# A change to a kernel

A Trainium2 kernel in raw Bass. Each change is traced through the code before it is run; then its result is given, and at the end why.

## The inputs

From the reference program:

~~~python
D_MODEL = 1024
BATCH = 1
SEQ = 1024
DEPTH = 1
N_META = 16
CHUNK = 128
HGRN_HEADS = 4
HGRN_HEAD_DIM = 128
HGRN_WIDTH = HGRN_HEADS * HGRN_HEAD_DIM
CONV_GROUPS = 4
CONV_WIDTH_CH = 512
CONV_K = 3
MIX_WIDTH = HGRN_WIDTH + CONV_WIDTH_CH
IN_PROJ_WIDTH = 4 * HGRN_WIDTH + 3 * CONV_WIDTH_CH
N_EXPERTS = 64
TOP_K = 8
EXPERT_FF = 256
SHARED_FF = 256
ROUTED_SCALE = 2.5
EXPERT_BLOCK = 128
EPS = 1e-6
kernel_name = 'hymba_hgrn2_shortconv_moe'
_drawn_inputs = setup_inputs
def setup_inputs(seed: int = 0) -> dict:
    key = jax.random.key(seed)
    ks = jax.random.split(key, 20)
    nrm = jax.random.normal
    return {
        'x': nrm(ks[0], (BATCH, SEQ, D_MODEL), jnp.float32),
        'meta_tokens': nrm(ks[1], (N_META, D_MODEL), jnp.float32),
        'norm_mix_g': 1.0 + 0.02 * nrm(ks[2], (DEPTH, D_MODEL), jnp.float32),
        'w_in': nrm(ks[3], (DEPTH, D_MODEL, IN_PROJ_WIDTH), jnp.float32) * D_MODEL ** -0.5,
        'lb_table': 0.5 * nrm(ks[4], (DEPTH + 1, HGRN_WIDTH), jnp.float32),
        'hgrn_norm_g': 1.0 + 0.02 * nrm(ks[5], (DEPTH, HGRN_WIDTH), jnp.float32),
        'conv_w': nrm(ks[6], (DEPTH, CONV_K, CONV_WIDTH_CH), jnp.float32) * CONV_K ** -0.5,
        'conv_norm_g': 1.0 + 0.02 * nrm(ks[7], (DEPTH, CONV_WIDTH_CH), jnp.float32),
        'w_out': nrm(ks[8], (DEPTH, MIX_WIDTH, D_MODEL), jnp.float32) * MIX_WIDTH ** -0.5,
        'norm_ffn_g': 1.0 + 0.02 * nrm(ks[9], (DEPTH, D_MODEL), jnp.float32),
        'w_router': nrm(ks[10], (DEPTH, D_MODEL, N_EXPERTS), jnp.float32) * D_MODEL ** -0.5,
        'router_bias': 0.01 * nrm(ks[11], (DEPTH, N_EXPERTS), jnp.float32),
        'w_gate_e': nrm(ks[12], (DEPTH, N_EXPERTS, D_MODEL, EXPERT_FF), jnp.float32) * D_MODEL ** -0.5,
        'w_up_e': nrm(ks[13], (DEPTH, N_EXPERTS, D_MODEL, EXPERT_FF), jnp.float32) * D_MODEL ** -0.5,
        'w_down_e': nrm(ks[14], (DEPTH, N_EXPERTS, EXPERT_FF, D_MODEL), jnp.float32) * EXPERT_FF ** -0.5,
        'w_gate_s': nrm(ks[15], (DEPTH, D_MODEL, SHARED_FF), jnp.float32) * D_MODEL ** -0.5,
        'w_up_s': nrm(ks[16], (DEPTH, D_MODEL, SHARED_FF), jnp.float32) * D_MODEL ** -0.5,
        'w_down_s': nrm(ks[17], (DEPTH, SHARED_FF, D_MODEL), jnp.float32) * SHARED_FF ** -0.5,
        'norm_final_g': 1.0 + 0.02 * nrm(ks[18], (D_MODEL,), jnp.float32),
    }
def setup_inputs(seed=0):
    import zlib
    import numpy as np
    out = dict(_drawn_inputs(seed))
    spreads = {}
    factors = {}
    for name, (base, spread) in spreads.items():
        noise = np.random.default_rng([zlib.crc32(name.encode()), seed]).standard_normal(out[name].shape)
        drawn = base * np.exp(spread * noise) if base else spread * noise
        out[name] = __import__('jax').numpy.asarray(drawn.astype(out[name].dtype))
    for name, factor in factors.items():
        out[name] = (out[name] * factor).astype(out[name].dtype)
    return out
~~~

## The kernel

This version passes the check below. Parts that the changes do not touch are left out, as marked.

~~~python
import itertools
import concourse.bass as bass
from concourse import mybir
from contextlib import ExitStack
F32 = mybir.dt.float32
F32R = mybir.dt.float32r
I32 = mybir.dt.int32
ALU = mybir.AluOpType
ACT = mybir.ActivationFunctionType
P = 128
D = 1024
KT = D // P
T = 1024
TT = T // P
META = 16
ALL = META + T
HEADS = 4
# ... lines 18 to 22 left out
LEVELS = [64, 32, 16, 8, 4, 2, 1]
CAP = 160
# ... lines 25 to 31 left out
TABLE_ROWS = E_N * CHUNKS + 1
ROUTED_SCALE = 2.5
KEPT = 5
COL_Q, COL_F, COL_I, COL_GB, COL_CV = 0, HW, 2 * HW, 3 * HW, 5 * HW
Z_LOW = -80.0
class Chain:
    def __init__(self, engine, sem):
        self.engine, self.sem, self.base, self.k = engine, sem, 0, 0
    def __call__(self, ins):
        ins.then_inc(self.sem, 1)
        self.k += 1
        self.engine.wait_ge(self.sem, self.base + self.k)
    def enter(self, i, steps):
        self.start = self.base + self.k
        self.steps, self.base, self.k = steps, i * steps + self.start, 0
    def leave(self, turns):
        assert self.k == self.steps, (self.k, self.steps)
        self.base, self.k = self.start + turns * self.steps, 0
def bcast(ap, n):
    return ap.rearrange("p (a o) -> p a o", o=1).to_broadcast([ap.shape[0], ap.shape[1], n])
def shared(nc, tensors):
    with ExitStack() as ctx:
        return [ctx.enter_context(nc.sbuf_tensor(name, shape, F32R)) for name, shape in tensors]
def setup(nc, ctx, ins, K):
    def sb(name, shape, dt=F32):
        return ctx.enter_context(nc.sbuf_tensor(name, shape, dt))
    K.ident = sb("ident", [P, P])
    K.ones = sb("ones", [P, P])
    K.tab = sb("tables", [P, max((3 + RUNS) * ITEMS, 2 * HW)])
    K.idx = K.tab[:, 0:ITEMS].bitcast(I32)
    K.gate = [K.tab[:, (1 + k) * ITEMS:(2 + k) * ITEMS] for k in range(2)]
    K.quart = K.tab[:, 3 * ITEMS:(3 + RUNS) * ITEMS].bitcast(I32)
    K.expert = sb("expert", [1, ITEMS], I32)
    K.pairs = sb("pairs", [1, 1], I32)
    K.eps = sb("eps", [P, 1])
    (K.WF,) = shared(nc, (("wf_parts", [P, 4, D]),))
    K.wi = sb("wi", [P, KT, HW])
    slots = K.wi[:, :, :].rearrange("p t n -> p (t n)")
    K.XQ = [slots[:, i * RUNS * DQ:(i + 1) * RUNS * DQ] for i in (0, 2)]
    K.XS0 = slots[:, RUNS * DQ:2 * RUNS * DQ].rearrange("p (t c) -> p t c", t=KT)
    K.slot = [slots[:, i * D:i * D + D] for i in range(4)]
    (K.WQ,) = shared(nc, (("wq_parts", [P, 12, D]),))
    K.place = sb("place", [P, 2 * 3 * KT * FF])
    K.s_g = [ctx.enter_context(nc.semaphore(f"gathered{i}")) for i in range(2)]
# ... lines 76 to 82 stand in the diff
    def keep(name, shape, dt=F32):
        return ctx_out.enter_context(nc.sbuf_tensor(name, shape, dt))
    (WI0,) = shared(nc, (("wi_high", [P, KT, HW]),))
    K.G = keep("G", [P, HEADS, T])
    (WI1,) = shared(nc, (("wi_low", [P, KT, HW]),))
    K.QO = keep("QO", [P, HEADS, T])
    K.GL, K.QH = (w[:, :, :].rearrange("p t n -> p (t n)").rearrange("p (h t) -> p h t", h=HEADS) for w in (WI0, WI1))
    at = 2 * HEADS * ALL + 2 * D
    K.LO3 = K.WQ[:, :, :].rearrange("p k n -> p (k n)")[:, at:at + D]
    K.V = K.place[:, 0:HEADS * ALL].rearrange("p (c t) -> p c t", t=ALL)
    K.ng = keep("ng", [P, 2, HEADS])
    with ExitStack() as ctx:
        def sb(name, shape, dt=F32):
            return ctx.enter_context(nc.sbuf_tensor(name, shape, dt))
        def ps(name, shape):
            return ctx.enter_context(nc.psum_tensor(name, shape, F32))
        sem = lambda n: ctx.enter_context(nc.semaphore(n))
        VT = sb("VT", [P, TT, HW])
        VM = K.tab[0:META, 0:HW]
        FP = K.G[:, :, :].rearrange("p h t -> p (h t)").rearrange("p (c h t) -> p c h t", c=TT, h=HEADS)
        FM = sb("FM", [P, HEADS, META])
        xt = K.place[:, 0:(TT + 1) * D].rearrange("p (j n) -> p j n", n=D)
        junk = K.place[:, (TT + 1) * D:(TT + 2) * D]
        xs = [K.place[:, (TT + 2 + i) * D:(TT + 3 + i) * D] for i in range(2)]
        (XP,) = shared(nc, (("xn_parts", [P, 2, D]),))
        XN = sb("xn", [P, 2, D])
        xn = [XN[:, i, :].rearrange("p (t n) -> p t n", t=KT) for i in range(2)]
        ss = sb("ss", [P, TT + 1])
        rstd = sb("rstd", [P, TT + 2])
        gmix = sb("gmix", [P, KT])
        wi = K.wi
        spare = wi[:, :, :].rearrange("p t n -> p (t n)")
        WI = (WI0, WI1)
        def chunk(a):
            return a.rearrange("p (t n) -> p t n", t=KT)
        (WLO,) = shared(nc, (("w_low", [P, 2, D]),))
        WB = sb("wbuf", [P, 2, D])
        wbuf = [chunk(WB[:, i, :]) for i in range(2)]
# ... lines 121 to 124 left out
        masks = sb("masks", [P, len(LEVELS), HEADS * 64], mybir.dt.int16)
# ... lines 126 to 140 left out
        lbt = rest[:, 288:288 + 2 * HEADS].rearrange("p (k h) -> p k h", h=HEADS)
        Z, EZ, SG, KK, BB, QS, QE, DK, KE, KTS, VC, ST, SCT = (tile(k, n) for k, n in enumerate(names))
        LF = Z
        DD, WW = ([spare[:, 2 * D + HW * (2 * k + i):2 * D + HW * (2 * k + i + 1)].rearrange("p (h t) -> p h t", h=HEADS)
                   for i in range(2)] for k in range(2))
        blast = sb("blast", [P, HEADS])
        oml, lb = lbw[:, 3, :], lbw[:, 2, :]
        bank = [ps(f"bank{i}", [P, 512]) for i in range(2)]
        bankm = ps("bankm", [P, 512])
        sc = [ps(f"sc{i}", [P, HEADS * P]) for i in range(2)]
        kt_ps, o_ps, st_ps = ps("kt_ps", [P, HEADS, P]), ps("o_ps", [P, HEADS, P]), ps("st_ps", [P, HEADS, P])
        pt = [s[:, :].rearrange("p (a n) -> p a n", a=4) for s in sc] + [kt_ps, o_ps]
        s_x = [sem(f"x_in{j}") for j in range(4)]
        s_m, s_wi = sem("meta_and_gmix_in"), [sem(f"wi_in{i}") for i in range(2)]
        s_c0, s_c = sem("consts_cleared"), sem("consts_set")
        s_ss, s_rt, s_rs = sem("squares_summed"), sem("root"), sem("rstd_ready")
        s_xs, s_tr = sem("x_scaled"), sem("x_transposed")
        s_ev, s_hi, s_lo = sem("xT_stored"), sem("xT_high"), sem("xT_low")
        s_w = [sem(f"w_in{i}") for i in range(4)]
        s_mm, s_out = sem("projected"), sem("projection_stored")
        s_cst0, s_cst = sem("masks_cleared"), sem("masks_set")
        s_d, s_t = sem("dve_steps"), sem("turns")
        s_vec, s_conv = sem("vectors_in"), sem("conv_steps")
        s_lbx, s_lbe = sem("lb_shifted"), sem("lb_exp")
        s_wsh, s_wsl = sem("w_high"), sem("w_low")
        s_pw, s_ph, s_pl = [sem(f"late_w_in{i}") for i in range(2)], sem("late_w_high"), sem("late_w_low")
        s_ps = [sem(f"late_w_stored{i}") for i in range(2)]
        s_ez, s_zz, s_fv, s_lf = sem("exp_z"), sem("z_held"), sem("f_ready"), sem("log_f")
        s_cp = sem("chunk_copied")
        s_blank, s_blanks = sem("blank_rows"), sem("blank_rows_written")
        blank, fill = xs[0], xs[1][:, 0:2 * CAP].rearrange("p (c w) -> p c w", w=2)
        tbl_rows = tbl_d.rearrange("(i c) w -> i (c w)", c=CAP)
        s_ow, s_oh = sem("wo_chunk_in"), sem("wo_chunk_scaled_high")
        s_ol, s_ost = sem("wo_chunk_low"), sem("wo_chunk_stored")
        wo_raw, wo_hi, wo_lo = XN[:, 0, :], XP[:, 1, 0:HW], XP[:, 1, HW:2 * HW]
        s_dd, s_ww0, s_ww, s_s, s_p = sem("decay_logs"), sem("decays"), sem("factors"), sem("scores"), sem("scores_kept")
        s_de, s_ee = sem("end_logs"), sem("end_decays")
# ... lines 178 to 184 stand in the diff
        NI = KT // 2
        FQ = V_GROUPS + 5 * L1
        LATE = 4 * HEADS
        CONV = 22
        CUTS = (0, META + 3 * P, META + 6 * P, ALL)
        BLOCKS = [slice(a, b) for a, b in zip(CUTS, CUTS[1:])]
        AHEAD = (2 * KT, 3 * KT // 2)
# ... lines 192 to 197 stand in the diff
            return META if order[c] == TT else P
        def tokens_of(c):
            return slice(0, META) if order[c] == TT else slice(META + order[c] * P, META + order[c] * P + P)
        @block.sync
        def _(sp):
            def load_x(j):
                if j >= 4:
                    sp.wait_ge(s_x[j - 4], 16)
                sp.dma_start(xt[:, j, :], x[:, j, :]).then_inc(s_x[j % 4], 16)
            load_x(0)
            sp.dma_start(gmix[:, :], ins["norm_mix_g"].rearrange("l (p t) -> p (l t)", t=KT)).then_inc(s_m, 16)
            sp.dma_start(xt[0:META, TT, :], ins["meta_tokens"]).then_inc(s_m, 16)
            for k in range(2):
                sp.dma_start(K.wi[:, 4 * k:4 * k + 4, :], w_in[:, 4 * k:4 * k + 4, COL_I:COL_I + HW]).then_inc(s_wi[k], 16)
            for j in range(1, TT):
                load_x(j)
            for s, col in ((0, COL_F), (1, COL_Q)):
                sp.dma_start(wbuf[s], w_in[:, :, col:col + P]).then_inc(s_w[s], 16)
            sp.dma_start(cw[:, :, :].rearrange("p k h -> p (k h)"), ins["conv_w"].rearrange("l k (h p) -> p (l k h)", p=P),
                         allow_slow_non_contiguous=True).then_inc(s_vec, 16)
            for k, name in enumerate(("hgrn_norm_g", "conv_norm_g")):
                sp.dma_start(K.ng[:, k, :], ins[name].rearrange("l (h p) -> p (l h)", p=P),
                             allow_slow_non_contiguous=True).then_inc(s_vec, 16)
            sp.wait_ge(s_tr, TT + 1)
            sp.dma_start(lbt[:, :, :], ins["lb_table"].rearrange("l (h p) -> p l h", p=P),
                         allow_slow_non_contiguous=True).then_inc(s_vec, 16)
            sp.wait_ge(s_blank, 3)
            for a in range(0, TABLE_ROWS, P):
                n = min(P, TABLE_ROWS - a)
                sp.dma_start(tbl_rows[a:a + n, :], fill[0:n, :, :].rearrange("i c w -> i (c w)")).then_inc(s_blanks, 16)
            for a in range(T, T + CAP, P):
                n = min(P, T + CAP - a)
                sp.dma_start(xn2_d[a:a + n, :], blank[0:n, :]).then_inc(s_blanks, 16)
                sp.dma_start(acc_d[a:a + n, :], blank[0:n, :]).then_inc(s_blanks, 16)
            with sp.Fori(1, L1) as i:
                for s, col in ((0, COL_F), (1, COL_Q)):
                    sp.wait_ge(s_wsl, i * 2 + (NI + s - 1))
# ... lines 235 to 238 left out
            for c in range(HEADS):
# ... lines 240 to 242 left out
                for half in range(2):
                    cols = slice(HW * half, HW * half + HW)
                    sp.wait_ge(s_ol, 2 * c + half + 1)
                    sp.dma_start(K.wo_high_d[:, c, cols], wo_hi.bitcast(F32)).then_inc(s_ost, 16)
                    sp.dma_start(K.wo_low_d[:, c, cols], wo_lo.bitcast(F32)).then_inc(s_ost, 16)
            sp.wait_ge(s_ost, 32 + 64 * HEADS)
        @block.gpsimd
        def _(pool):
# ... lines 251 to 262 left out
            def store_late(h, k):
                pool.wait_ge(s_pl, h * 4 + (k + 1))
                pool.sem_inc(s_t, 1)
                pool.dma_start(parts_d[:, bass.ds(h * 4 + k, 1), :, :], duo[k % 2].rearrange("p (o k) n -> p o k n", o=1)) \
# ... lines 267 to 275 left out
            for l, half in enumerate(LEVELS):
# ... lines 277 to 287 left out
            def load_parts(h, k):
                pool.wait_ge(s_ps[k % 2], 16 * (2 * h + k // 2 + 1))
                if h or k >= 2:
                    pool.wait_ge(s_mm, FQ + 10 * h + (-2, 0, 3, 6)[k])
                to = (K.WF[:, 0:2, :], WLO[:, :, :])[k % 2]
                pool.dma_start(to, parts_d[:, h * 4 + k, :, :]).then_inc(s_w[2 + k % 2], 16)
# ... lines 294 to 299 left out
            pool.sem_inc(s_conv, CONV)
# ... lines 301 to 304 left out
            step = Chain(pool, s_conv)
            step.base = CONV
            for h in range(HEADS):
                stored = FQ + 10 * h
# ... lines 309 to 334 left out
                assert step.k == CONV * (h + 1)
        @block.tensor
        def _(pe):
# ... lines 338 to 350 left out
            def values(j):
# ... lines 352 to 364 left out
                last.then_inc(s_mm, 1)
            def project(s, out, cols, base):
# ... lines 367 to 369 left out
                last.then_inc(s_mm, 1)
# ... lines 371 to 387 left out
            def pieces(hh, r, first, last):
                i = hh * 2 + r
                base = hh * 10 + (FQ + 6 * r)
# ... lines 391 to 393 left out
                for s in range(2):
                    for b, (out, cols) in enumerate(parts):
                        for t in range(KT):
                            if first <= k and (last is None or k < last):
# ... lines 398 to 403 left out
                                if t == KT - 1:
                                    done.then_inc(s_mm, 1)
                                yield max(cols.stop - cols.start, 2 * P)
                            k += 1
            def turn(hh, r, ahead):
                i = hh * 2 + r
                NS = len(LEVELS) + 1
                def level(l):
# ... lines 412 to 417 left out
                    else:
                        half = LEVELS[l - 1]
                        pe.wait_ge(s_ww, i * len(LEVELS) + l)
# ... lines 421 to 427 left out
                if ahead:
# ... lines 429 to 475 left out
        @block.scalar
        def _(act):
# ... lines 478 to 494 left out
            def keep_values(j):
                act.wait_ge(s_mm, j + 1)
# ... lines 497 to 550 left out
            def store(base, k, out, src):
                act.wait_ge(s_mm, base + k)
# ... lines 553 to 571 left out
            def store_f(i, base):
                act.wait_ge(s_mm, base + 1)
                act.sem_inc(s_t, 1)
                last = act.copy(FM[:, bass.ds(i, 1), :], bankm[:, 0:META])
                for b in range(3):
                    src = part_bank(b)[:, META if b == 0 else 0:]
                    first, n = max(CUTS[b] - META, 0) // P, src.shape[1] // P
                    if b:
                        act.wait_ge(s_mm, base + 1 + b)
# ... lines 581 to 600 left out
            base = FQ - 5
# ... lines 602 to 617 left out
            store(FQ, 1, *group(0, 0, 0))
            act.copy(QS[:, :, :], K.QO[:, :, 0:P]).then_inc(s_cp, 1)
            act.wait_ge(s_vec, 64)
            def turn(h, r, ahead):
                i = h * 2 + r
                base = h * 10 + (FQ + 6 * r)
# ... lines 624 to 633 left out
                def decays(l):
                    act.wait_ge(s_dd, i * len(LEVELS) + l + 1)
                    if l >= 2:
                        act.wait_ge(s_s, i * (len(LEVELS) + 1) + l)
                    act.activation(WW[(l + 1) % 2][:, :, :], DD[l % 2][:, :, :], ACT.Exp).then_inc(s_ww0, 1)
                act.wait_ge(s_oev, i + 1)
# ... lines 640 to 651 left out
                if ahead:
# ... lines 653 to 667 left out
                if ahead:
                    log_f(P, i + 3)
                    act.wait_ge(s_conv, h * CONV + (CONV if r == 0 else 2 * CONV - 2))
                    act.sem_inc(s_t, 1)
                    store(base, 7 if r == 0 else 5, *group(h + r, 1 - r, 0))
                if ahead:
                    act.wait_ge(s_ww, (i + 1) * len(LEVELS))
# ... lines 675 to 678 left out
                act.copy(K.QO[:, :, bass.ds(i * P, P)], o_ps[:, :, :]).then_inc(s_oev, 1)
# ... lines 680 to 684 left out
        @block.vector
        def _(dve):
# ... lines 687 to 776 left out
            dve.wait_ge(s_out, FQ - 2)
            dve.wait_ge(s_cst, 1 + len(LEVELS))
# ... lines 779 to 795 left out
            dve.sem_inc(s_oev, 1)
# ... lines 797 to 802 left out
            def turn(i, ahead):
                NL = len(LEVELS)
                def logs(l):
                    half = LEVELS[l]
# ... lines 807 to 811 left out
                def factors(l):
                    half = LEVELS[l]
                    w0, w1 = halves(WW[(l + 1) % 2], half)
                    dve.wait_ge(s_ww0, i * NL + l + 1)
                    tt(w0, w0, halves(KK[:, :, :], half)[0], ALU.mult)
                    tt(w1, w1, halves(QS[:, :, :], half)[1], ALU.mult).then_inc(s_ww, 1)
                def keep_scores(l):
                    half = LEVELS[l]
                    dve.wait_ge(s_s, i * (NL + 1) + l + 2)
                    dve.sem_inc(s_t, 1)
                    _, late = halves(SCT[:, :, :], half)
                    bank_v = sc[(l + 1) % 2][:, 0:HEADS * 64].rearrange("p (b r) -> p b r", r=half)
                    mask_v = masks[:, l, :].rearrange("p (b r) -> p b r", r=half)
                    step(nc.vector.copy_predicated(late, mask_v, bank_v))
                    dve.sem_inc(s_p, 1)
                logs(0)
                end_log(P)
                logs(1)
                dve.wait_ge(s_cp, i + 1)
                dve.sem_inc(s_t, 1)
                factors(0)
                logs(2)
                dve.wait_ge(s_s, i * (NL + 1) + 1)
                step(tt(SCT[:, :, :], sc[0][:, :].rearrange("p (h t) -> p h t", h=HEADS),
                        K.ident[:, :].rearrange("p (o t) -> p o t", o=1).to_broadcast([P, HEADS, P]), ALU.mult))
                dve.sem_inc(s_p, 1)
                for l in range(1, NL):
                    factors(l)
                    if l + 2 < NL:
                        logs(l + 2)
                    keep_scores(l - 1)
                    if l == 2:
                        dve.wait_ge(s_ee, i + 2)
                        step(tt(KE[:, :, :], KK[:, :, :], DK[:, :, :], ALU.mult))
                        dve.sem_inc(s_ke, 1)
                    if l == NL - 1:
                        step(nc.vector.tensor_copy(blast[:, :].rearrange("p (h o) -> p h o", o=1), QE[:, :, P - 1:P]))
                        tt(QE[:, :, :], QE[:, :, :], QS[:, :, :], ALU.mult)
                    if ahead and l == 1:
                        clamp(P, FP[:, bass.ds(i + 1, 1), :, :].rearrange("p o h t -> p (o h) t"))
                    if ahead and l >= 3:
                        sigmoid(slice(l - 3, l - 2), P, i + 3)
                    if ahead and l == NL - 1:
                        gate(P)
                keep_scores(NL - 1)
# ... lines 857 to 862 stand in the diff
                    last = stt(ST[:, h, :], ST[:, h, :], blast[:, h:h + 1], st_ps[:, h, :], ALU.mult, ALU.add)
                step(last)
                dve.sem_inc(s_stk, 1)
            with dve.Fori(0, HEADS - 1) as h:
                step.enter(h, 40)
                for r in range(2):
                    turn(h * 2 + r, True)
            step.leave(HEADS - 1)
            for r in range(2):
                turn(2 * HEADS - 2 + r, r == 0)
def turn_rows(nc, XS, XQ):
    return nc.vector.transpose(XS.rearrange("p t (s j) -> p s t j", s=RUNS),
                               XQ.rearrange("p (s i t) -> p s t i", s=RUNS, t=KT))
def phase_out_route(nc, ins, K, block, xn2_d, acc_d, tbl_d):
    w_out = ins["w_out"].rearrange("l (c p) n -> p (l c) n", p=P)
    x = ins["x"].rearrange("b (j p) n -> p (b j) n", p=P)
    G, YC = K.G, K.V[:, :, META:ALL]
    with ExitStack() as ctx:
        def sb(name, shape, dt=F32):
            return ctx.enter_context(nc.sbuf_tensor(name, shape, dt))
        def ps(name, shape):
            return ctx.enter_context(nc.psum_tensor(name, shape, F32))
        sem = lambda n: ctx.enter_context(nc.semaphore(n))
        wo = sb("wo", [P, HEADS, D])
        WO = ctx.enter_context(nc.sbuf_tensor("wo_high", [P, HEADS, D], F32R))
        wds = K.SW[:, 4 * D:6 * D].rearrange("p (f n) -> p f n", f=2)
        gffn = K.SW[:, 6 * D:7 * D]
        H = [K.SW[:, 7 * D:8 * D], sb("H1", [P, D])[:, :]] + K.slot
        NH = len(H)
        wgs, wus = (K.SW[:, 2 * k * D:2 * (k + 1) * D].rearrange("p (t f) -> p t f", t=KT) for k in range(2))
        work = K.place[:, HEADS * ALL:2 * HEADS * ALL]
        R = [work[:, i * D:i * D + D].rearrange("p (h t) -> p h t", h=2 * HEADS) for i in range(2)]
        X2 = [work[:, (2 + i) * D:(3 + i) * D] for i in range(2)]
        sg = [K.place[:, 2 * HEADS * ALL + i * HW:2 * HEADS * ALL + i * HW + HW].rearrange("p (h t) -> p h t", h=HEADS)
              for i in range(2)]
        last_hs = K.place[:, 2 * HEADS * ALL + 2 * D:2 * HEADS * ALL + 2 * D + 2 * P]
        tail = K.place[:, 2 * HEADS * ALL + 3 * D:]
# ... lines 900 to 909 left out
        before = K.place[:, 5 * KT * FF:5 * KT * FF + P]
# ... lines 911 to 923 left out
        td = [ps(f"td{i}", [P, 4, P]) for i in range(2)]
        gub = ps("gub", [P, 4, P])
        sm = ps("sm", [P, 4 * E_N])
        s_w, s_ws = sem("router_in"), sem("shared_in")
        s_wo, s_c = [sem(f"wo_in{i}") for i in range(2)], sem("gffn_in")
        s_h = [sem(f"h_in{i}") for i in range(NH)]
        s_k0, s_k = sem("patterns_cleared"), sem("patterns_set")
        s_sig, s_ag = sem("sigmoids"), sem("slots_written")
        s_sq, s_ms, s_rt = sem("squares"), sem("mean_squares"), sem("roots")
        s_y, s_op, s_h2 = sem("mixed"), sem("out_projected"), sem("residual_added")
        s_s2, s_r2, s_x2 = sem("squares_summed2"), sem("root2"), sem("xn2_ready")
        s_t2, s_e2 = sem("xn2_turned"), sem("xn2_kept")
        s_xw = [sem(f"xn2_written{i}") for i in range(2)]
        s_lg, s_sc, s_mk, s_ga, s_rk, s_sl = (sem(n) for n in ("logits", "scores_r", "chosen", "gates_r", "ranks", "ranks_read"))
        s_pay, s_sca, s_ti = sem("payload"), sem("table_scattered"), sem("table_in")
        s_gu, s_sg, s_hs, s_yd, s_a = (sem(n) for n in ("shared_gate_up", "sig_shared", "hidden_shared", "shared_out", "acc_tile"))
        s_ao = K.s_ao
        s_route, s_turns = sem("all_chosen_rows_indices"), sem("counted_experts_turned")
        s_tx, s_pre = sem("rest_repeated"), sem("first_weights_in")
        s_d = sem("dve_steps2")
        s_wg, s_mx, s_mh = sem("wo_parts_in"), sem("gated_mixed"), sem("gated_high")
        K.s_tile_done = s_a
        xn2v = xn2_d[0:T, :].rearrange("(j p) n -> p j n", p=P)
        accv = acc_d[0:T, :].rearrange("(j p) n -> p j n", p=P)
        tbl_rows = tbl_d.rearrange("(i c) w -> i (c w)", c=CAP)
        N_SET = 5
        LAG = 3
        SLOT_TILES = (2, 3, 4, 5)
        SOON = (2, 3)
        K.rows_kept = 16 * (TT - len(SLOT_TILES))
        def xT_of(j):
            return K.xT[:, :, j % KEPT * P:j % KEPT * P + P]
        def low_of(h):
            return K.LO[:, h, :] if h < HEADS - 1 else K.LO3
        def gu_of(j):
            return ms[0] if j == TT - 2 else gub
        def hs_of(j):
# ... lines 961 to 973 stand in the diff
                sp.dma_start(H[j], x[:, j, :]).then_inc(s_h[j], 16)
            sp.dma_start(wgs, ins["w_gate_s"].rearrange("l (p t) n -> p (l t) n", t=KT)).then_inc(s_ws, 16)
            sp.dma_start(wus, ins["w_up_s"].rearrange("l (p t) n -> p (l t) n", t=KT)).then_inc(s_ws, 16)
            sp.dma_start(wds[:, :, :], ins["w_down_s"].rearrange("l (f p) n -> p (l f) n", p=P)).then_inc(s_ws, 16)
            def write_acc(j):
                sp.wait_ge(s_a, j + 1)
                sp.dma_start(accv[:, j, :], H[j % NH]).then_inc(s_ag if j in SLOT_TILES else s_ao, 16)
            for j in range(TT):
                if j >= 5:
                    write_acc(j - 5)
                    if j - 5 + NH < TT:
                        sp.wait_ge(s_ao, 16 * (j - 4))
                        sp.dma_start(H[j - 5], x[:, j - 5 + NH, :]).then_inc(s_h[j - 5], 16)
                sp.wait_ge(s_x2, j + 1)
                sp.dma_start(xn2v[:, j, :], X2[j % 2]).then_inc(s_xw[j % 2], 16)
            for k in range(2):
                sp.wait_ge(s_xw[k], 16 * (TT // 2))
            sp.wait_ge(s_t2, TT)
            for e in range(2):
                for k, src in enumerate(expert_weights(ins)[:3 - e]):
                    sp.dma_start(K.WR[e][k][:, :].rearrange("p (o t f) -> p o t f", o=1, t=src.shape[2]), src[:, e:e + 1, :, :]) \
                        .then_inc(s_pre, 16)
            for j in range(TT - 5, TT):
                write_acc(j)
# ... lines 998 to 1003 stand in the diff
            pool.iota(e0[:, :], [[CHUNKS * CAP, E_N]], base=1, channel_multiplier=0, allow_small_or_imprecise_dtypes=True).then_inc(s_k, 1)
            pool.iota(pidx[:, :], [[0, 1]], base=-E_N, channel_multiplier=1, allow_small_or_imprecise_dtypes=True).then_inc(s_k, 1)
            pool.iota(twos, [[2, 32]], base=1, channel_multiplier=0, allow_small_or_imprecise_dtypes=True).then_inc(s_k, 1)
            pool.iota(pay[:, :, :, 0], [[P, TT], [0, TOPK]], base=0, channel_multiplier=1,
                      allow_small_or_imprecise_dtypes=True).then_inc(s_k, 1)
            pool.wait_ge(s_k0, 3)
            pool.affine_select(out=before[:, :], in_=before[:, :], compare_op=ALU.is_gt, fill=0.0,
                               base=0, pattern=[[1, P]], channel_multiplier=-1).then_inc(s_k, 1)
            for j in range(TT):
                for k in range(TOPK):
                    pool.wait_ge(s_pay, j * TOPK + k + 1)
                    pool.indirect_dma_start(tbl_d, bass.IndirectOffsetOnAxis(ap=si[:, j * TOPK + k:j * TOPK + k + 1], axis=0),
                                            pay[:, j, k, :], None).then_inc(s_sca, 16)
            pool.wait_ge(s_route, 2)
            pool.wait_ge(s_sca, 16 * TT * TOPK)
            pool.indirect_dma_start(tbl.rearrange("i c w -> i (c w)"), None, tbl_rows,
                                    bass.IndirectOffsetOnAxis(ap=rowi[:, :], axis=0)).then_inc(s_ti, 16)
            pool.wait_ge(s_ag, 16 * len(SLOT_TILES))
            pool.wait_ge(s_route, 3)
            quarters_d = xn2_d.rearrange("r (b n) -> (r b) n", b=QUARTERS)
            for n in range(2):
                for s in range(RUNS):
                    pool.indirect_dma_start(K.XQ[n][:, s * DQ:(s + 1) * DQ], None, quarters_d,
                                            bass.IndirectOffsetOnAxis(ap=K.quart[:, n * RUNS + s:n * RUNS + s + 1], axis=0)).then_inc(K.s_g[n], 16)
            pool.wait_ge(s_ti, 16)
        @block.tensor
        def _(pe):
            done = {"turn": 0, "down": 0}
            def means(j):
                pe.wait_ge(s_sq, j + 1)
                if j:
                    pe.wait_ge(s_rt, j)
                for k in range(2):
                    last = pe.matmul(ms[k][:, :, :].rearrange("p h t -> p (h t)"), K.ones[:, :],
                                     R[j % 2][:, HEADS * k:HEADS * k + HEADS, :].rearrange("p h t -> p (h t)"), start=True, stop=True)
                last.then_inc(s_ms, 1)
            def project(j, half, part):
                pe.wait_ge(s_y, 2 * j + part + 1)
                if part == 0:
                    if j:
                        pe.wait_ge(s_h2, 2 * (j - 1) + half + 1)
                    else:
# ... lines 1046 to 1052 stand in the diff
                        pe.matmul(op[half][:, :], high, WO[:, h, cols], start=False, stop=False)
                        pe.matmul(op[half][:, :], high, low_of(h)[:, cols], start=False, stop=False)
                        last = pe.matmul(op[half][:, :], low, WO[:, h, cols], start=False, stop=(h == HEADS - 1))
                    else:
                        pe.matmul(op[half][:, :], YC[:, h, rows], wo[:, h, cols], start=(h == 0), stop=False)
                if part:
                    last.then_inc(s_op, 1)
            def turn(j):
                pe.wait_ge(s_x2, j + 1)
                if j:
                    pe.wait_ge(s_e2, j)
                if done["down"]:
                    pe.wait_ge(s_a, done["down"])
                rows = X2[j % 2].rearrange("p (k t) -> p t k", t=KT)
                for t in range(KT):
                    last = pe.transpose(td[t // 4][:, t % 4, :], rows[:, t, :], K.ident[:, :])
                last.then_inc(s_t2, 1)
                done["turn"] += 1
            def logits(j):
                if j == 0:
                    pe.wait_ge(s_w, 32)
                pe.wait_ge(s_e2, j + 1)
                if j:
                    pe.wait_ge(s_sl, j)
                for t in range(KT):
                    last = pe.matmul(sm[:, 0:E_N], xT_of(j)[:, t, :], wr[:, t, :], start=(t == 0), stop=(t == KT - 1))
                last.then_inc(s_lg, 1)
            def ranks(j):
                if j == 0:
                    pe.wait_ge(s_k, N_SET)
                pe.wait_ge(s_mk, j + 1)
                last = pe.matmul(sm[:, E_N:2 * E_N], before[:, :], MK[:, :], start=True, stop=(j == 0))
                if j:
                    last = pe.matmul(sm[:, E_N:2 * E_N], K.ones[:, :], MS[:, :], start=False, stop=True)
                last.then_inc(s_rk, 1)
            def hidden_free(j):
                if j == 0:
                    pe.wait_ge(s_ws, 48)
# ... lines 1091 to 1171 left out
        @block.scalar
        def _(act):
# ... lines 1174 to 1178 left out
            def roots(j):
                act.wait_ge(s_ms, j + 1)
                for k in range(2):
                    last = act.activation(R[j % 2][:, HEADS * k:HEADS * k + HEADS, :], ms[k][:, :, :], ACT.Sqrt,
                                          bias=K.eps[:, 0:1], scale=1.0 / P)
                last.then_inc(s_rt, 1)
            def keep(j):
                act.wait_ge(s_t2, j + 1)
                if j >= KEPT:
                    act.wait_ge(s_gu, j - KEPT + 1)
                for k in range(2):
                    last = act.copy(xT_of(j)[:, 4 * k:4 * k + 4, :], td[k][:, :, :])
                last.then_inc(s_e2, 1)
            def row_squares(j):
                if j:
                    act.wait_ge(s_s2, j)
                act.wait_ge(s_h2, 2 * j + 2)
                if j >= 2:
                    act.wait_ge(s_t2, j - 1)
                    act.wait_ge(s_xw[j % 2], 16 * (j // 2))
                act.activation(X2[j % 2], H[j % NH], ACT.Square, accum_out=sh[:, j:j + 1]).then_inc(s_s2, 1)
                act.wait_ge(s_s2, j + 1)
                act.activation(sh[:, TT + j:TT + j + 1], sh[:, j:j + 1], ACT.Sqrt, bias=K.eps[:, 0:1], scale=1.0 / D).then_inc(s_r2, 1)
            def score(j):
                act.wait_ge(s_lg, j + 1)
                if j:
                    act.wait_ge(s_ga, j)
                act.activation(SC[:, :], sm[:, 0:E_N], ACT.Sigmoid).then_inc(s_sc, 1)
            def shared_sigmoid(j):
                act.wait_ge(s_gu, j + 1)
                if j:
                    act.wait_ge(s_hs, j)
                act.activation(sgs[:, :, :], gu_of(j)[:, 0:2, :], ACT.Sigmoid).then_inc(s_sg, 1)
            def gate_sigmoid(j):
                if j >= 2:
                    act.wait_ge(s_y, 2 * j - 2)
                act.activation(sg[j % 2], G[:, :, j * P:j * P + P], ACT.Sigmoid).then_inc(s_sig, 1)
# ... lines 1216 to 1221 stand in the diff
            gate_sigmoid(1)
            squares(1)
            gated_high(0)
            roots(1)
            for j in range(TT):
                if j + 2 < TT:
                    squares(j + 2)
                    roots(j + 2)
                if j >= 1:
                    keep(j - 1)
                if j + 1 < TT:
                    gated_high(j + 1)
                row_squares(j)
                if j >= 1:
                    score(j - 1)
                if j >= LAG:
                    shared_sigmoid(j - LAG)
                if j + 2 < TT:
                    gate_sigmoid(j + 2)
            keep(TT - 1)
            score(TT - 1)
            for j in range(TT - LAG, TT):
                shared_sigmoid(j)
        @block.vector
        def _(dve):
            step = Chain(dve, s_d)
            tt, ts, stt = nc.vector.tensor_tensor, nc.vector.tensor_scalar, nc.vector.scalar_tensor_tensor
            def mix(j):
                dve.wait_ge(s_rt, j + 1)
                r, cols = R[j % 2], slice(j * P, j * P + P)
                conv, gated = r[:, HEADS:2 * HEADS, :], r[:, 0:HEADS, :]
                step(nc.vector.reciprocal(conv, conv))
                for h in range(HEADS):
                    last = stt(YC[:, h, cols], YC[:, h, cols], K.ng[:, 1, h:h + 1], conv[:, h, :], ALU.mult, ALU.mult)
                last.then_inc(s_y, 1)
                if j:
                    residual(j - 1, 0)
# ... lines 1259 to 1329 left out
            mix(0)
# ... lines 1331 to 1333 left out
            for j in range(TT):
                if j + 1 < TT:
                    mix(j + 1)
# ... lines 1337 to 1397 left out
def expert_weights(ins):
    return (ins["w_gate_e"].rearrange("l e (p t) f -> p (l e) t f", t=KT),
            ins["w_up_e"].rearrange("l e (p t) f -> p (l e) t f", t=KT),
            ins["w_down_e"].rearrange("l e (f p) n -> p (l e) f n", p=P))
def phase_experts(nc, ins, K, block, xn2_d, acc_d, out):
    weights = expert_weights(ins)
    WR = K.WR
    with ExitStack() as ctx:
        def sb(name, shape, dt=F32):
            return ctx.enter_context(nc.sbuf_tensor(name, shape, dt))
        def ps(name, shape):
            return ctx.enter_context(nc.psum_tensor(name, shape, F32))
        sem = lambda n: ctx.enter_context(nc.semaphore(n))
# ... lines 1411 to 1423 left out
        quarters_d = xn2_d.rearrange("r (b n) -> (r b) n", b=QUARTERS)
        acc_q = acc_d.rearrange("r (j n) -> (r j) n", j=QUARTERS)
# ... lines 1426 to 1443 left out
        accv = acc_d[0:T, :].rearrange("(j p) n -> p j n", p=P)
# ... lines 1445 to 1450 left out
        @block.sync
        def _(sp):
# ... lines 1453 to 1472 left out
            sp.dma_start(gf[:, :], ins["norm_final_g"].rearrange("(o n) -> o n", o=1).to_broadcast([P, D])).then_inc(s_gf, 16)
# ... lines 1474 to 1489 left out
        @block.gpsimd
        def _(pool):
# ... lines 1492 to 1508 left out
            def add_rows(n, q, ending):
# ... lines 1510 to 1518 left out
                pool.indirect_dma_start(acc_d, bass.IndirectOffsetOnAxis(ap=si[q][0][:, :], axis=0), YE[q][:, :], None,
# ... lines 1520 to 1523 left out
            def turn_(i, q, ahead):
                n = i * 2 + q
                if ahead >= 2:
                    gather(q, n + 4)
                add_rows(n, q, ahead < 2)
# ... lines 1529 to 1546 left out
        @block.tensor
        def _(pe):
# ... lines 1549 to 1579 left out
            def turn_(i, q, ahead):
                n = i * 2 + q
                if ahead >= 1:
# ... lines 1583 to 1598 left out
        @block.scalar
        def _(act):
# ... lines 1601 to 1626 left out
            def turn_(i, q, ahead):
                n = i * 2 + q
                if ahead >= 1:
                    high_down(q, n, i + 1)
                if ahead >= 1:
                    sigmoid(0, n + 1)
                if ahead >= 3:
                    gather_rows(q, n + 4, i * LANDED + 2 * LANDED)
                if ahead == 1:
                    high_down(1 - q, n + 1, i + (q + 1))
                if ahead >= 1:
# ... lines 1638 to 1666 left out
        @block.vector
        def _(dve):
# ... lines 1669 to 1688 left out
            def turn_(i, q, ahead):
                n, o = i * 2 + q, 1 - q
                low_down(q, n)
                if ahead >= 2:
                    turned(q, n + 2, i * LANDED + 2 * LANDED)
                if ahead >= 1:
                    hidden(0, o, n + 1)
                    hidden(1, o, n + 1)
            turned(1, None, LANDED)
            hidden(0, 0, 0)
            hidden(1, 0, 0)
            last = pairs(dve)
            with dve.Fori(0, last) as i:
                step.enter(i, 12)
                for q in two:
                    turn_(i, q, 2)
            step.leave(last)
            turn_(last, 0, 2)
            turn_(last, 1, 1)
            turn_(last + 1, 0, 0)
            dve.wait_ge(s_gf, 16)
            for j in range(TT):
                dve.wait_ge(s_r, j + 2)
                nc.vector.reciprocal(rt[:, j:j + 1], rt[:, j:j + 1]).then_inc(s_o, 1)
                dve.wait_ge(s_o, 2 * j + 1)
                nc.vector.scalar_tensor_tensor(A[j][:, :], A[j][:, :], rt[:, j:j + 1], gf[:, :], ALU.mult, ALU.mult).then_inc(s_o, 1)
def build(nc, ins, out):
    xn2_d = nc.dram_tensor("xn2_rows", (T + CAP, D), F32, kind="Internal").ap()
    acc_d = nc.dram_tensor("acc_rows", (T + CAP, D), F32, kind="Internal").ap()
    tbl_d = nc.dram_tensor("slot_table", (TABLE_ROWS * CAP, 2), F32, kind="Internal").ap()
    wo_parts_d = [nc.dram_tensor(f"wo_{part}_rows", (P, HEADS, D), F32, kind="Internal").ap() for part in ("high", "low")]
    parts_d = nc.dram_tensor("late_parts", (P, 4 * HEADS, 2, D), F32R, kind="Internal").ap()
    class Kept:
        pass
    K = Kept()
    K.wo_high_d, K.wo_low_d = wo_parts_d
    with ExitStack() as ctx, ExitStack() as both:
        setup(nc, ctx, ins, K)
        with ExitStack() as wide:
            (K.XH,) = shared(nc, (("xT_high", [P, KT, ALL]),))
            K.xT = wide.enter_context(nc.sbuf_tensor("xT", [P, KT, KEPT * P], F32))
            K.LO = wide.enter_context(nc.sbuf_tensor("wo_low", [P, HEADS - 1, D], F32R))
            wide.enter_context(nc.sbuf_tensor("to_xT_high", [P, KT * (ALL - KEPT * P) - (HEADS - 1) * D], F32))
# ... lines 1732 to 1739 stand in the diff
        "w_router", "router_bias", "w_gate_e", "w_up_e", "w_down_e", "w_gate_s", "w_up_s", "w_down_s", "norm_final_g"]
def kernel(**inputs):
    import numpy as np
    import concourse.bacc as bacc
    from concourse.bass_utils import run_bass_kernel_spmd
    nc = bacc.Bacc("TRN2", target_bir_lowering=False, num_devices=1)
    arrays, ins = {}, {}
    for name in _INS:
        a = np.ascontiguousarray(inputs[name])
        arrays[f"in_{name}"] = a
        ins[name] = nc.dram_tensor(f"in_{name}", a.shape, mybir.dt.from_np(a.dtype), kind="ExternalInput").ap()
    out = nc.dram_tensor("out_0", (1, T, D), F32, kind="ExternalOutput").ap()
    build(nc, ins, out)
    r = run_bass_kernel_spmd(nc, [arrays], core_ids=[0])
    return r.results[0]["out_0"]
~~~

## The check

Each version is built for the chip and then run in the instruction-level simulator with its race detector on. The run must end, and the outputs must be finite and agree with the reference within bounds. A version can fail by a data race, a semaphore race, a deadlock, NaN or inf, wrong values, a read of memory that it has not written, or a refusal by the build. The simulator fills memory that was never written with NaN and refuses most reads of bytes that still belong to an earlier tile.

## Change 1, to the kernel above

~~~diff
--- before.py
+++ after.py
@@ -76,7 +76,7 @@
     K.s_ao = ctx.enter_context(nc.semaphore("acc_written"))
     K.s_xk = ctx.enter_context(nc.semaphore("x_turned"))
     K.WR = [[K.place[:, (3 * i + k) * KT * FF:(3 * i + k + 1) * KT * FF] for k in range(3)] for i in range(2)]
-def phase_front(nc, ctx_out, ins, K, parts_d, xn2_d, acc_d, tbl_d):
+def phase_front(nc, ctx_out, ins, K, block, parts_d, xn2_d, acc_d, tbl_d):
     w_out = ins["w_out"].rearrange("l (c p) n -> p (l c) n", p=P)
     w_in = ins["w_in"].rearrange("l (p t) n -> p (l t) n", t=KT)
     x = ins["x"].rearrange("b (j p) n -> p (b j) n", p=P)
@@ -178,7 +178,6 @@
         s_ke, s_kt, s_kts = sem("k_end"), sem("k_end_turned"), sem("k_end_stored")
         s_kq = sem("kq_ready")
         s_o, s_oev, s_st, s_stk = sem("o_ready"), sem("o_stored"), sem("state_term"), sem("state_kept")
-        block = ctx.enter_context(nc.Block())
         order = list(range(TT + 1))
         L1, L2 = HEADS, TT
         V_GROUPS = TT + 1
@@ -192,6 +191,10 @@
         BETWEEN = [HW * n for n in (3, 8, 11, 14, 17, 20, 23)]
         BEFORE_TURN = HW * 25
         HALVES = [slice(META, META + 4 * P), slice(META + 4 * P, ALL)]
+        K.s_last_rows, K.rows_done = s_oev, 2 * HEADS + 1
+        K.s_pool_steps, K.pool_done = s_conv, CONV * (HEADS + 1)
+        K.s_projected, K.all_projected = s_mm, FQ + 10 * HEADS
+        K.s_decays, K.values_copied = s_ww0, len(LEVELS) * (2 * HEADS - 1) + 1
         def part_bank(b):
             return (bankm, bank[0], bank[1])[b][:, 0:CUTS[b + 1] - CUTS[b]]
         def rows_of(c):
@@ -857,6 +860,8 @@
                 if ahead:
                     sums(P, i + 3)
                     dve.sem_inc(s_kq, 1)
+                if not ahead:
+                    return
                 dve.wait_ge(s_st, i + 2)
                 dve.wait_ge(s_o, i + 1)
                 for h in range(HEADS):
@@ -961,13 +966,18 @@
             return last_hs.rearrange("p (f t) -> p f t", f=2) if j == TT - 1 else hs
         @block.sync
         def _(sp):
+            sp.dma_start(WO[:, 0:2, :].bitcast(F32), K.wo_high_d[:, 0:2, :]).then_inc(s_wg, 16)
+            sp.wait_ge(K.s_decays, K.values_copied)
             for k in range(2):
                 sp.dma_start(wo[:, :, 512 * k:512 * k + 512], w_out[:, HEADS:KT, 512 * k:512 * k + 512]).then_inc(s_wo[k], 16)
-            sp.dma_start(WO[:, :, :].bitcast(F32), K.wo_high_d).then_inc(s_wg, 16)
+            sp.wait_ge(K.s_projected, K.all_projected)
+            sp.dma_start(WO[:, 2:HEADS, :].bitcast(F32), K.wo_high_d[:, 2:HEADS, :]).then_inc(s_wg, 16)
             sp.dma_start(K.LO[:, :, :].bitcast(F32), K.wo_low_d[:, 0:HEADS - 1, :]).then_inc(s_wg, 16)
-            sp.dma_start(K.LO3.bitcast(F32), K.wo_low_d[:, HEADS - 1, :]).then_inc(s_wg, 16)
             sp.dma_start(H[0], x[:, 0, :]).then_inc(s_h[0], 16)
             sp.dma_start(gffn[:, :], ins["norm_ffn_g"].to_broadcast([P, D])).then_inc(s_c, 16)
+            sp.wait_ge(K.s_last_rows, K.rows_done)
+            sp.wait_ge(K.s_pool_steps, K.pool_done)
+            sp.dma_start(K.LO3.bitcast(F32), K.wo_low_d[:, HEADS - 1, :]).then_inc(s_wg, 16)
             sp.dma_start(wr, ins["w_router"].rearrange("l (p t) n -> p (l t) n", t=KT)).then_inc(s_w, 16)
             sp.dma_start(bias, ins["router_bias"].to_broadcast([P, E_N])).then_inc(s_w, 16)
             for j in range(1, NH):
@@ -998,6 +1008,7 @@
             sp.wait_ge(s_pre, 16 * 5)
         @block.gpsimd
         def _(pool):
+            pool.wait_ge(K.s_last_rows, K.rows_done)
             pool.memset(before[:, :], 1.0).then_inc(s_k0, 1)
             pool.iota(lowi[:, :], [[0, 1]], base=0, channel_multiplier=1, allow_small_or_imprecise_dtypes=True).then_inc(s_k0, 1)
             pool.iota(rowc[:, :], [[0, 1]], base=0, channel_multiplier=CHUNKS, allow_small_or_imprecise_dtypes=True).then_inc(s_k0, 1)
@@ -1046,7 +1057,7 @@
                         pe.wait_ge(s_wo[half], 16)
                 rows, cols = slice(j * P, j * P + P), slice(512 * half, 512 * half + 512)
                 if part and j == 0 and half == 0:
-                    pe.wait_ge(s_wg, 48)
+                    pe.wait_ge(s_wg, 64)
                 for h in range(HEADS):
                     if part:
                         high, low = K.QH[:, h, rows], K.GL[:, h, rows]
@@ -1216,6 +1227,7 @@
             def gated_high(j):
                 act.wait_ge(s_mx, j + 1)
                 act.activation(K.QH[:, :, j * P:j * P + P], R[j % 2][:, 0:HEADS, :], ACT.Copy).then_inc(s_mh, 1)
+            act.wait_ge(K.s_pool_steps, K.pool_done)
             squares(0)
             roots(0)
             gate_sigmoid(0)
@@ -1732,8 +1744,8 @@
             with ExitStack() as mix:
                 (K.XL,) = shared(nc, (("xT_low", [P, KT, ALL]),))
                 K.SW = mix.enter_context(nc.sbuf_tensor("SW", [P, KT * ALL], F32))
-                phase_front(nc, mix, ins, K, parts_d, xn2_d, acc_d, tbl_d)
                 block = both.enter_context(nc.Block())
+                phase_front(nc, mix, ins, K, block, parts_d, xn2_d, acc_d, tbl_d)
                 phase_out_route(nc, ins, K, block, xn2_d, acc_d, tbl_d)
         phase_experts(nc, ins, K, block, xn2_d, acc_d, out)
 _INS = ["x", "meta_tokens", "norm_mix_g", "w_in", "lb_table", "hgrn_norm_g", "conv_w", "conv_norm_g", "w_out", "norm_ffn_g",
~~~

### Trace

**Step 1. The hunks in order.**
- `phase_front` takes `block`; its own `nc.Block()` goes, so front and route share one block and the end-of-block join between them disappears.
- New handles: `s_oev` to 9, `s_conv` to 110, `s_mm` to 69, `s_ww0` to 50.
- DVE `turn` returns before the state update when `ahead` is false.
- Route sync: reordered loads of `WO`, `wo`, `LO`, `LO3`, with new waits; `s_wg` now gets four DMAs.
- Route pool waits on `s_oev`; PE waits 64 on `s_wg`; ACT waits on `s_conv`.
- `build` opens the block before the front.

**Step 2. The four counts.** `s_oev`: `dve.sem_inc(s_oev, 1)` once, then one ACT `.then_inc(s_oev, 1)` for each of 8 turns: 9 = `2 * HEADS + 1`. `s_conv`: `pool.sem_inc(s_conv, CONV)` is 22, and `step.k == CONV * (h + 1)` adds 88 by h = 3: 110. `s_ww0`: turn i starts at 7i by `dve.wait_ge(s_ww0, i * NL + l + 1)`, so 50 is `decays(0)` of i = 7. `s_mm`: FQ = 9 + 20 = 29; a head's groups run from FQ + 10h + 1 to FQ + 10h + 10, since r = 1 stores base + 5 = FQ + 10h + 11, the next head's first. The last head ends at 69. All four are reachable.

**Step 3. Can the new sync waits deadlock?** Sync's last front wait is `s_ost` at 32 + 256 = 288; the later waits are on increments by PE, ACT, DVE and pool. Those engines' front programs need no sync DMA issued after that point, as far as printed: every sync load for them stands earlier in the same queue. No cycle appears.

**Step 4. `s_wg`.** `WO[:, 0:2]`, `WO[:, 2:HEADS]`, `LO`, `LO3`: 4 × 16 = 64. The Trainium skill's DMA page says an intermediate value does not show which bytes landed; PE waits for the full sum, so all four have landed.

**Step 5. What lies under `wo` and `WO`?** By the stack order, assuming contexts release and reuse the same space, `wo` (4096 floats) takes `VT` (8 × 512 = 4096). `WO` then covers `FM` (64), `XN` (2048), the small `ss`, `rstd`, `gmix`, and most of `WB`. `WO[:, 0:2]` is 2048 floats: `FM` and all but 64 of `XN`.

`XN` holds `wo_raw`, and `XP` over it holds `wo_hi`, `wo_lo`. `sp.wait_ge(s_ost, 32 + 64 * HEADS)` covers the last stores, hence also the reads that produced those halves. Is the last read of `FM` older? It is the meta chunk's input, used before the turns; the exact `s_ol` producer is left out, so only the likely order can be stated.

`WO[:, 2:]` reaches `WB`/`WLO`, which `load_parts` fills for PE's late projections. `sp.wait_ge(K.s_projected, K.all_projected)` stands in front, and these MATMULs complete in program order.

**Step 6. `wo` over `VT`.** `sp.wait_ge(K.s_decays, K.values_copied)` waits for ACT's `decays(0)` of the last turn. If the `VT` to `VC` copy stands on ACT ahead of it, after `act.wait_ge(s_oev, i + 1)`, the strict FIFO closes this. The copy itself is in left-out lines; the name `values_copied` fits but is no proof.

**Step 7. `LO`, `H[0]`, `gffn`.** `LO` begins 5120 floats into `XH`; `H[0]` and `gffn` lie in `SW` over `XL`. PE reads both only for projections, and the 69 wait precedes these DMAs.

**Step 8. `LO3`, `before` and the other pool writes.** `LO3` is `place[10368:11392]`, `before` is `place[10240:10368]`, both over `WQ`. The DMA follows 9 on `s_oev` and 110 on `s_conv`; the memset follows 9 on `s_oev`. ACT's last copy of `o_ps` follows PE's last output MATMULs, so earlier PE reads of `WQ` are finished. `H[1]` reaches the region of `masks`; its DMA is behind the same waits, and the last output needs the last `keep_scores`. Holds.

**Step 9. Early return on DVE.** Turn 7 drops `s_st`, `s_o`, the `ST` update and one `step`. `step.leave` has already run, so no 40-step assertion breaks; `ST` has no later reader. Nobody now waits for the last `s_st`. Could PE still read `KTS` or `VC` while route tiles overwrite them? Every route writer over them is gated through the output copy; PE would need to issue the state MATMUL after the output one. `s_ke` is raised at l = 2, while output needs level 6, and DVE's own order asks `s_st` before `s_o`. PE's lines 429 to 475 are left out, so this remains a small risk.

**Step 10. Does DVE run into the route too soon?** `mix(0)` starts `dve.wait_ge(s_rt, j + 1)`, and `s_rt` needs ACT's route work, itself after the last output copy. The three `s_k0` increments are all on pool. Lines before `mix(0)` are partly left out.

**Step 11. ACT.** `act.wait_ge(K.s_pool_steps, K.pool_done)` orders pool's convolution writes in `K.V` before `squares(0)`. Row 0 of `QO` was stored in turn 0, and turn 7's wait of 8 on `s_oev` covers turns 0 to 6. Row 7 comes many `s_ms` round trips later: `s_sq` is raised after that copy, PE answers, ACT waits. `R[0]` at `place[4160:5184]` lies over `WQ`, whose reads ended before the last output. Ordered.

**Step 12. PSUM.** The front holds eight banks and the route eight (the `ms` and `op` declarations are left out). Suppose any front bank is reused: its readers are ACT and DVE. The first means MATMUL waits for ACT's `s_sq`, after all ACT front reads and, through the output copy, after DVE's last score read. The unread last `st_ps` is written by PE, which later writes the bank in order. No collision follows.

**Step 13. Semaphores and DRAM.** The front's semaphore contexts now exit inside the live block, while `K.s_last_rows` and the others are still waited on. Would route semaphores take their numbers with old counts? The route and the experts already share a block and hand over `K.s_tile_done = s_a` this way, but the allocator is unseen. `tbl_d` blanks raise `s_blanks`; its waiter is left out, yet `blank` and `fill` lie in `place` under `WQ`, so a wait on it before they are refilled is likely.

**Step 14. Forecast.** No printed line yields a race, hang or missing write; counts agree, and each early load has a matching wait. The riskiest access is the DMA into `wo` over `VT`, closed by `sp.wait_ge(K.s_decays, K.values_copied)` provided the copy precedes `decays(0)`. A pass is expected; the most likely failure would be a data race on a reused front tile, then a semaphore race from reused numbers.

Verdict before the run: it passes the check (chance of passing: 70 in 100).

### Result

The version passed the check. It also gave the right result on a Trainium2 chip.

## Why change 1 passed

A near version failed with a data race:

~~~text
RaceCondition: Single-core race (core 0)
WRITE(place) without proper synchronization with prior op READ(place) which is Pool instruction #171, but this WRITE is only synchronized with Pool instructions through #161. The current op is SDMA packets on HWDGE queue of SP (qSPDynamicHW) engines 0,1,2,3,4,5,6,7,8,9,10,11,12,13,14,15 (#60 on engine 0).
Prior Instruction I-519 :  PL TensorTensor wait:S[conv_steps]>=107 out=[dt.float32@place_set+3904:[[12288, 128], [1, 256]]] in=[dt.float32@place_set+3904:[[12288, 128], [1, 256]], dt.float32@place_set+11856:[[12288, 128], [1, 256]]] op=AluOpType.add  update:S[conv_steps]++1
[cut]
~~~

From that version to this one:

~~~diff
--- before.py
+++ after.py
@@ -977,4 +977,5 @@
             sp.dma_start(gffn[:, :], ins["norm_ffn_g"].to_broadcast([P, D])).then_inc(s_c, 16)
             sp.wait_ge(K.s_last_rows, K.rows_done)
+            sp.wait_ge(K.s_pool_steps, K.pool_done)
             sp.dma_start(K.LO3.bitcast(F32), K.wo_low_d[:, HEADS - 1, :]).then_inc(s_wg, 16)
             sp.dma_start(wr, ins["w_router"].rearrange("l (p t) n -> p (l t) n", t=KT)).then_inc(s_w, 16)
~~~

Removing the front's own block lets sync's route loads start while Pool is still convolving. The near version breaks at a load into `place`.

`sp.wait_ge(K.s_last_rows, K.rows_done)` follows ACT's output copies only. The last ACT wait on `s_conv` printed in the front, at h = 3, r = 0, asks for 88, so that wait does not imply head 3's steps. `sp.wait_ge(K.s_pool_steps, K.pool_done)` asks for 110 = 22 × 5, the whole convolution.

The near version differs by that line alone. Its message shows an SP DMA write to `place`, ordered only through Pool #161, against Pool #171 (I-519), which waits for `conv_steps` 107 and reads elements 3904 to 4160 and 11856 to 12112. `LO3` covers 10368 to 11392 and touches neither range. The colliding write is therefore likely `wr` or `bias`, in or near `tail` from 11392; their definitions are left out. The wait stands before all three loads.

The rule comes from the code and the message: a DMA that reuses scratch must be ordered after the last read of it, here by a wait that covers Pool's last step. Before the change, the end of the front's separate block supplied that order.

The trace in hindsight. The forecast was right. Step 8 decided it: "The DMA follows 9 on `s_oev` and 110 on `s_conv`", with 110 recounted in step 2. Yet it checked `LO3` against PE's reads of `WQ`, and never asked what Pool still reads there or where `wr` and `bias` land, which is what the wait protects. Step 14 named `wo` over `VT` as riskiest instead.

Steps 5, 6, 9, 10, 12 and 13 rested partly on left-out lines or on the allocator. The pass settles, in the simulator, the doubts about the `VT` copy's order, the last state MATMUL and reused semaphore numbers; the right result on the chip agrees without proving the order.

To carry over. When two phases are merged into one block, take each early DMA into reused scratch and find the wait or barrier that orders it after the last access of every engine that touched those bytes, directly or through an engine that had itself waited for it; a wait on one engine's output does not cover another engine's remaining steps that it had not waited for.
